# A change to a kernel

A Trainium2 kernel in Tile. Each change is traced through the code before it is run; then its result is given, and at the end why.

## The inputs

From the reference program:

~~~python
D_MODEL = 2048
BATCH = 1
SEQ = 512
DEPTH = 1
CHUNK = 64
HEAD_DIM = 128
N_HEADS_SB = 8
N_HEADS_FOX = 8
W_SB = N_HEADS_SB * HEAD_DIM
W_FOX = N_HEADS_FOX * HEAD_DIM
MIX_WIDTH = W_SB + W_FOX
IN_COLS = 3 * W_SB + 3 * W_FOX + N_HEADS_FOX
D_FF = 4 * D_MODEL
Q_BLOCK = 128
EPS = 1e-6
kernel_name = "hybrid_stickbreaking_fox_block"
_drawn_inputs = setup_inputs
def setup_inputs(seed: int = 0) -> dict:
    key = jax.random.key(seed)
    ks = jax.random.split(key, 12)
    f32 = jnp.float32
    x = jax.random.normal(ks[0], (BATCH, SEQ, D_MODEL), f32)
    g_attn = 1.0 + 0.05 * jax.random.normal(ks[1], (DEPTH, D_MODEL), f32)
    w_in = jax.random.normal(ks[2], (DEPTH, D_MODEL, IN_COLS), f32) * D_MODEL ** -0.5
    b_f = jax.random.uniform(ks[3], (DEPTH, N_HEADS_FOX), f32, 1.0, 4.0)
    g_out_sb = 1.0 + 0.05 * jax.random.normal(ks[4], (DEPTH, W_SB), f32)
    g_out_fox = 1.0 + 0.05 * jax.random.normal(ks[5], (DEPTH, W_FOX), f32)
    w_out = jax.random.normal(ks[6], (DEPTH, MIX_WIDTH, D_MODEL), f32) * MIX_WIDTH ** -0.5
    g_mlp = 1.0 + 0.05 * jax.random.normal(ks[7], (DEPTH, D_MODEL), f32)
    w_up = jax.random.normal(ks[8], (DEPTH, D_MODEL, D_FF), f32) * D_MODEL ** -0.5
    w_down = jax.random.normal(ks[9], (DEPTH, D_FF, D_MODEL), f32) * D_FF ** -0.5
    g_final = 1.0 + 0.05 * jax.random.normal(ks[10], (D_MODEL,), f32)
    return {"x": x, "g_attn": g_attn, "w_in": w_in, "b_f": b_f,
            "g_out_sb": g_out_sb, "g_out_fox": g_out_fox, "w_out": w_out,
            "g_mlp": g_mlp, "w_up": w_up, "w_down": w_down, "g_final": g_final}
def setup_inputs(seed=0):
    import zlib
    import numpy as np
    out = dict(_drawn_inputs(seed))
    spreads = {}
    factors = {}
    for name, (base, spread) in spreads.items():
        noise = np.random.default_rng([zlib.crc32(name.encode()), seed]).standard_normal(out[name].shape)
        drawn = base * np.exp(spread * noise) if base else spread * noise
        out[name] = __import__('jax').numpy.asarray(drawn.astype(out[name].dtype))
    for name, factor in factors.items():
        out[name] = (out[name] * factor).astype(out[name].dtype)
    return out
~~~

## The kernel

This version passes the check below. Parts that the changes do not touch are left out, as marked.

~~~python
from contextlib import ExitStack
import concourse.bass as bass
import concourse.tile as tile
from concourse import mybir
from concourse._compat import with_exitstack
from concourse.masks import make_identity
F32 = mybir.dt.float32
F32R = mybir.dt.float32r
AF = mybir.ActivationFunctionType
ALU = mybir.AluOpType
PSUM = bass.MemoryType.PSUM
P = 128
NT = 512
TB = NT // P
D = 2048
KC = D // P
NH = 8
DFF = 4 * D
EPS = 1e-6
SCALE = P ** -0.5
NEG = -1.0e30
WSB = NH * P
O1 = 6 * WSB
NU = DFF // P // 2
HEAD_AT = [33, 62, 96, 134, 163, 195, 230, 265, 294, 327, 362, 395.5, 419, 444, 468, 495]
TURN, WEIGH, SUM, VALUES_END = 22, 6, 7, 503
LEFT_AT = {1: 5, 6: 6, 2: 4, 5: 7, 3: 3, 7: 5, 4: 3}
OFF_Q = [896, 1024, 512, 0]
OFF_T = [0, 512, 1024, 896]
@with_exitstack
def block_kernel(ctx, tc, x, g_attn, w_in, b_f, g_out_sb, g_out_fox, w_out, g_mlp, w_up, w_down, g_final, y):
    nc = tc.nc
    pe, act, dve, pool, sp = nc.tensor, nc.scalar, nc.vector, nc.gpsimd, nc.sync
    x = x[0]
    y = y[0]
    w_in, w_out, w_up, w_down = w_in[0], w_out[0], w_up[0], w_down[0]
    cp = ctx.enter_context(tc.tile_pool(name="const", bufs=1))
    wp = ctx.enter_context(tc.tile_pool(name="w", bufs=3))
    cp.tile([P, 96], F32, name="pad0")
    pad = ctx.enter_context(tc.tile_pool(name="pad", bufs=1, side="right"))
    pad.tile([P, 120], F32, name="pad2")
    up_cm = tc.tile_pool(name="u", bufs=1, side="right")
    up = up_cm.__enter__()
    dp = ctx.enter_context(tc.tile_pool(name="dp", bufs=1, space=bass.MemoryType.DRAM))
    acc_cm = tc.tile_pool(name="acc", bufs=4, space=PSUM)
    acc = acc_cm.__enter__()
    lows, casts, loads = [None], [None], [None]
    def split(hi, lo, src, scale=None):
        if scale is None:
            ins = casts[0] = act.copy(hi, src)
            lows[0] = dve.tensor_tensor(lo, src, hi.bitcast(F32), op=ALU.subtract)
        else:
            ins = act.mul(hi, src, scale)
            dve.scalar_tensor_tensor(lo, src, scale, hi.bitcast(F32), op0=ALU.mult, op1=ALU.subtract)
        return ins
    more_parts, turn = [], [0]
    def hi_lo(n):
        turn[0] += 1
        i = turn[0] % (3 + len(more_parts))
        if i >= 3:
            return [w[:, :n] for w in more_parts[i - 3]()]
        return [wp.tile([P, 2 * NT], F32R, tag=f"w{c}", name=f"w{c}")[:, :n] for c in "hl"]
    def load_w(src, a, b):
        raw = wp.tile([P, a, b], F32, tag="wraw", name="wraw")
        src = src if isinstance(src, list) else [src]
        for i, r in enumerate(src):
            n = b // len(src)
            loads[0] = sp.dma_start(raw[:, :, i * n:(i + 1) * n], r)
        out = []
        per = min(a, 2 * NT // b)
        for i in range(0, a, per):
            hi, lo = (w.rearrange("p (a b) -> p a b", a=per) for w in hi_lo(per * b))
            split(hi, lo, raw[:, i:i + per, :])
            out += [(hi[:, j, :], lo[:, j, :]) for j in range(per)]
        return out
    def mm3(out, sh, sl, mh, ml, first, last):
        pe.matmul(out, sh, mh, start=first, stop=False, skip_group_check=True)
        pe.matmul(out, sh, ml, start=False, stop=False, skip_group_check=True)
        return pe.matmul(out, sl, mh, start=False, stop=last, skip_group_check=True)
    ends = {}
    def rsqrt(out, v, a, b):
        act.activation(a, v, AF.Ln)
        act.activation(a, a, AF.Exp, scale=-0.5)
        dve.scalar_tensor_tensor(b, a, -0.5, v, op0=ALU.mult, op1=ALU.mult)
        dve.tensor_tensor(b, b, a, op=ALU.mult)
        dve.scalar_tensor_tensor(out, b, 1.5, a, op0=ALU.add, op1=ALU.mult)
    def row_rstd(ss, name):
        v = cp.tile([P, TB], F32, name=name + "v")
        dve.tensor_reduce(v, ss, axis=mybir.AxisListType.X, op=ALU.add)
        dve.tensor_scalar(v, v, 1.0 / D, EPS, op0=ALU.mult, op1=ALU.add)
        a = cp.tile([P, TB], F32, name=name + "a")
        b = cp.tile([P, TB], F32, name=name + "b")
        rsqrt(v, v, a, b)
        return v
    def along_free(trp, r, wide):
        for t in range(TB):
            dve.tensor_copy(wide[:, t * P:(t + 1) * P], r[:, t:t + 1].to_broadcast([P, P]))
        ps = trp.tile([P, NT], F32, tag="tr", name="trb")
        for t in range(TB):
            pe.transpose(ps[:, t * P:(t + 1) * P], wide[:, t * P:(t + 1) * P], ident)
        return ps
    def u_tile(c):
        return tuple(up.tile([P, NT], F32R, tag=f"u{p}{c}", name=f"u{p}") for p in "hl")
    ident = cp.tile([P, P], F32, name="ident")
    make_identity(nc, ident)
    g_rows = cp.tile([KC, P], F32, name="g_rows")
    act.dma_start(g_rows, g_attn[0].rearrange("(h p) -> h p", p=P))
    act.preload_act_table_set("natural_log_exp_and_others")
    g_in = cp.tile([P, KC], F32, name="g_in")
    g_rest = cp.tile([P, KC + 2 * NH], F32, name="g_rest")
    g_up, g_sb, g_fx = g_rest[:, :KC], g_rest[:, KC:KC + NH], g_rest[:, KC + NH:]
    bf = cp.tile([P, NH], F32, name="bf")
    cp.tile([P, 16], F32, name="pad1")
    ss1 = cp.tile([P, TB, 4], F32, name="ss1")[:, :, :2]
    ss2 = cp.tile([P, TB, 4], F32, name="ss2")
    ss3 = cp.tile([P, TB, 4], F32, name="ss3")
    mixp_cm = tc.tile_pool(name="mix", bufs=1, side="right")
    mixp = mixp_cm.__enter__()
    X = [mixp.tile([P, 2 * TB, NT], F32, tag=f"x{i}", name="x") for i in range(2)]
    md = [dp.tile([P, NT], F32, name=f"md{h}") for h in range(2 * NH)]
    cd = dp.tile([NH, NT], F32, name="cd")
    td = [dp.tile([P, 3, KC // 2, P], F32, name=f"td{u}") for u in range(NU)]
    up_rows = w_up.rearrange("(a i p) f -> i p a f", i=2, p=P)
    early = [u for u in range(NU) if u % 2 == 0 or u in (1, 5, 21, 31)]
    tw = [[dp.tile([P, 4, 2, NT], F32, name=f"tw{c}{j}") for j in range(4)] for c in range(2)]
    order = [NH + h for h in (6, 7, 0, 1, 2, 3, 4, 5)] + list(range(NH))
    def out_rows(half, j, n):
        e = order[NH * half + 2 * j]
        return w_out[e * P:(e + 2) * P, n * NT:(n + 1) * NT].rearrange("(a p) c -> p a c", p=P)
# ... lines 130 to 132 left out
    def load_unit(k):
        kind, at_ = units[k]
        if kind == "up":
            r = mixp.tile([P, 3, KC // 2, P], F32, tag=f"x{k % 2}", name="sums")
            for j, (i, c) in enumerate(((0, 2 * at_), (0, 2 * at_ + 1), (1, 2 * at_ + 1))):
                sp.dma_start(r[:, j], up_rows[i][:, :, c * P:(c + 1) * P])
        else:
            c, j = at_
            r = mixp.tile([P, 4, 2, NT], F32, tag=f"x{k % 2}", name="wsums")
            for b, (half, n) in enumerate(((0, 2 * c), (0, 2 * c + 1), (1, 2 * c + 1), (1, 2 * c))):
                sp.dma_start(r[:, b], out_rows(half, j, n))
        raws[k] = r
    drops, raws, waiting = [0], {}, []
    def drip(low, load):
        drops[0] += 1
        with tc.issue_after(load.ins):
            if drops[0] == 2:
                load_unit(0)
                load_unit(1)
            if waiting and waiting[0][0] <= drops[0]:
                load_unit(waiting.pop(0)[1])
        i, j = divmod(drops[0] - 6, 3)
# ... lines 155 to 168 left out
    hp_cm = tc.tile_pool(name="hp", bufs=1)
    hp = hp_cm.__enter__()
    FP, LT = {}, {}
    with tc.tile_pool(name="att", bufs=1, side="right") as at:
        utri = at.tile([P, P], F32R, name="utri")
        onesr = at.tile([P, P], F32R, name="onesr")
        hH = hp.tile([P, KC, NT], F32R, name="hH")
        hL = hp.tile([P, KC, NT], F32R, name="hL")
        xq = x.rearrange("(t p) c -> p t c", p=P)
        def transpose_x(k, trp):
            c, i = divmod(k, 4)
            ps = trp.tile([P, NT], F32, tag="tr", name="tr")
            for t in range(TB):
                pe.transpose(ps[:, t * P:(t + 1) * P], X[c // 2][:, c % 2 * TB + t, i * P:(i + 1) * P], ident)
            return split(hH[:, k, :], hL[:, k, :], ps, g_in[:, k:k + 1])
        def accumulate_v(c0, m, steps, prepare=None, more=None):
            per = NT // m
            banks = [acc.tile([P, NT], F32, tag="acc", name="accv") for _ in range(2 if more is not None else TB // per)]
            if more is not None:
                banks += [more.tile([P, NT], F32, tag="more", name="accm") for _ in range(2)]
            ps = [banks[t // per][:, t % per * m:(t % per + 1) * m] for t in range(TB)]
            k1, held = 0, []
            for j, step in enumerate(steps):
# ... lines 192 to 196 left out
                if prepare is None:
                    drip(lows[0], loads[0])
                held += [(k0 + i, w[i]) for i in range(step)]
                if prepare is None and j == len(steps) - 2:
                    continue
                for t in range(TB):
                    ts = slice(t * P, (t + 1) * P)
                    for k, wk in held:
                        ends[t] = mm3(ps[t], hH[:, k, ts], hL[:, k, ts], *wk, k == 0 and t % per == 0, k == KC - 1)
# ... lines 206 to 208 left out
        def all_of(steps):
            while True:
                try:
                    next(steps)
                except StopIteration as e:
                    return e.value
        spares, raw_turn = [], [0]
        def out_piece(p, c, j):
            src = out_rows(p > 1, j, 2 * c + (p == 3)) if p < 4 else tw[c][j][:, {5: 0, 7: 1, 6: 2, 4: 3}[p]]
            raw_turn[0] += 1
            i = raw_turn[0] % (3 + len(spares))
            raw = wp.tile([P, 2, NT], F32, tag="wraw", name="wraw") if i < 3 else spares[i - 3]()
            loads[0] = sp.dma_start(raw, src)
            hi, lo = (wp.tile([P, 2, NT], F32R, tag=f"w{q}", name=f"w{q}") for q in "hl")
            split(hi, lo, raw)
            return hi, lo
        def left_tile(p, pool_):
            LT[p] = tuple(pool_.tile([P, NH, 2 * P], F32R, tag=f"f{q}{LEFT_AT[p]}", name=f"a{q}{p}") for q in "hl")
        def left(p, j, k=1):
            m0, m1 = late["mixed"]
            ks = slice(2 * j, 2 * (j + k))
            a11, a21, a12, a22 = (m[:, ks, i:i + 2 * P] for m in (m0, m1) for i in (0, 2 * P))
            s = late["s"][j] if p in (5, 6, 3) else None
            if p == 5:
                dve.tensor_tensor(s, a21, a22, op=ALU.add)
            if p == 6:
                dve.tensor_tensor(s, s, a11, op=ALU.subtract)
            if p == 7:
                dve.tensor_tensor(a21, a11, a21, op=ALU.subtract)
            if p == 3:
                dve.tensor_tensor(a12, a12, s, op=ALU.subtract)
            if p == 1 and j < 2:
                out = [at.tile([P, 2, 2 * P], F32R, tag=f"a{q}{j}", name=f"a{q}1") for q in "hl"]
                late[1, j] = out
            else:
                out = [LT[p][q][:, ks] for q in range(2)]
            split(*out, {1: a11, 2: a12, 5: s, 6: s, 3: a12, 7: a21, 4: a22}[p])
        def out_product(ps, p, c, js, start, stop, pieces={}):
            for j in js:
                hi, lo = pieces[j] if j in pieces else out_piece(p, c, j)
                for t in range(2):
                    ts = slice(t * P, (t + 1) * P)
                    for i in range(2):
                        k = 2 * j + i
                        ah, al = (w[:, i, ts] for w in late[1, j]) if (1, j) in late and p == 1 else (w[:, k, ts] for w in LT[p])
                        mm3(ps[t], ah, al, hi[:, i], lo[:, i], start and k == 0, stop and k == NH - 1)
                yield 12 * 0.2267
        def take_v(ps, pairs=1):
            vs = [tuple(at.tile([P, TB, 2 * P], F32R, tag=f"v{c}", name=f"v{c}", bufs=3) for c in "hl") for _ in range(pairs)]
            for t in range(TB):
                for i, (vh, vl) in enumerate(vs):
                    with tc.issue_after(ends[t | 1 if pairs == 1 else t].ins):
                        split(vh[:, t, :], vl[:, t, :], ps[t][:, i * 2 * P:(i + 1) * 2 * P], r1[:, t:t + 1])
            return vs
        def project_q(c0, c, rb, at_):
            ps = acc.tile([P, NT], F32, tag="acc", name="accq")
            step = 8
            for k0 in range(0, KC, step):
                w = load_w(w_in[k0 * P:(k0 + step) * P, c0:c0 + P].rearrange("(a p) c -> p a c", p=P), step, P)
                drip(lows[0], loads[0])
                for i in range(step):
                    k = k0 + i
                    mm3(ps, *w[i], hH[:, k, :], hL[:, k, :], k == 0, k == KC - 1)
                    if i % 2:
                        yield 6 * 0.2267
            f = at.tile([P, NT], F32, tag="uh4", name="qf")
            dve.tensor_tensor(f, ps, rb, op=ALU.mult)
            hi, lo = u_tile(c)
            split(hi, lo, f)
            U[at_] = hi, lo
        def wide(name, dt=F32):
            return at.tile([P, 1280], dt, tag=name, name=name)
        def scores(q, k):
            s = atp.tile([P, 1536], F32, tag="s", name="s")
            for i in (3, 2, 0, 1):
                n = (i + 1) * P
                qs = slice(i * P, (i + 1) * P)
                mm3(s[:, OFF_Q[i]:OFF_Q[i] + n], q[0][:, qs], q[1][:, qs], k[0][:, :n], k[1][:, :n], i != 0, True)
            return s[:, :1280]
        def rows(w):
            return [w[:, OFF_Q[i]:OFF_Q[i] + (i + 1) * P] for i in range(TB)]
        def causal(w, op, fill):
            for d, n in ((w[:, P:1280].rearrange("p (a b) -> p a b", b=384)[:, :, 256:], 3), (w[:, 896:1024], 1)):
                pool.affine_select(out=d, in_=d, compare_op=op, fill=fill, base=0,
                                   pattern=[[0, n], [-1, P]] if n > 1 else [[-1, P]], channel_multiplier=1)
        def weigh(h, hc, w, gv, here):
            pt = atp.tile([P, 1536], F32, tag="s", name="pt")
# ... lines 296 to 304 left out
            o = atp.tile([P, NT], F32, tag="o", name="o")
# ... lines 306 to 309 left out
            os_ = at.tile([P, NT], F32, tag="ul4", name="os")
            ra = at.tile([P, NT], F32, tag="uh5", name="ra")
# ... lines 312 to 318 left out
            q = atp.tile([P, NT], F32, tag="o", name="ssq")
# ... lines 320 to 345 left out
        def bias_of(h):
            cb = at.tile([P, NT], F32, tag="cb", name="cb", bufs=2)
            sp.dma_start(cb, cd[h:h + 1, :].to_broadcast([P, NT]))
            return cb
        def attend_fox(h, hc, here):
# ... lines 351 to 356 left out
            ml = at.tile([P, P], F32, tag="ml", name="ml")
# ... lines 358 to 369 left out
        late = {}
        def v_columns(h):
            return 2 * WSB + h * P if h < NH else o0 + 2 * WSB + (h - NH) * P
        with tc.tile_pool(name="tr0", bufs=2, space=PSUM) as trp:
            def columns(out, v, n):
                ps = trp.tile([P, NT], F32, tag="tr", name="trg")
                pe.transpose(ps[:, :n], v, ident[:n, :n])
                dve.tensor_copy(out, ps[:, :n])
            def column_vectors(out, *rows):
                n = sum(r.shape[0] for r in rows)
                v = at.tile([n, P], F32, tag="rows", name="rows")
                i = 0
                for r in rows:
                    act.dma_start(v[i:i + r.shape[0], :], r)
                    i += r.shape[0]
                columns(out, v, n)
            X_AT = {0: 1, 1: 1, 2: 2, 4: 2, 6: 2, 8: 4, 12: 4}
# ... lines 387 to 406 left out
            eps = at.tile([P, 1], F32, name="eps")
            pool.memset(eps, EPS)
            r1 = row_rstd(ss1, "r1")
            psr = along_free(trp, r1, at.tile([P, NT], F32, tag="uh4", name="rw"))
            rb = at.tile([P, NT], F32, name="rb")
            rbq = at.tile([P, NT], F32, name="rbq")
            act.copy(rb, psr)
            act.mul(rbq, psr, SCALE)
            s = at.tile([P, P], F32, tag="uh5", name="tri")
# ... lines 416 to 418 left out
            one = at.tile([P, P], F32, tag="ul5", name="one")
            pool.memset(one, 1.0)
            dve.tensor_copy(onesr, one)
        with tc.tile_pool(name="attp", bufs=1, space=PSUM) as atp:
            fl = at.tile([P, TB, NH], F32, name="fl")
            cq = at.tile([P, TB, NH], F32, name="cq")
            lf = at.tile([P, TB, 2 * NH], F32R, name="lf")
            fe = at.tile([P, TB, NH], F32, name="fe")
            for t in range(TB):
                dve.scalar_tensor_tensor(fl[:, t, :], ps[t][:, 2 * P:], r1[:, t:t + 1], bf, op0=ALU.mult, op1=ALU.add)
            V = dict(enumerate(take_v(ps)))
# ... lines 430 to 434 left out
            cps = atp.tile([P, TB, 2 * NH], F32, tag="o", name="cps")
# ... lines 436 to 441 left out
            def turn_bias():
                cT = atp.tile([P, NT], F32, tag="o", name="cT")
                for t in range(TB):
                    pe.transpose(cT[:NH, t * P:(t + 1) * P], cq[:, t, :], ident)
                ckT = at.tile([NH, NT], F32, tag="ckT", name="ckT")
                act.copy(ckT, cT[:NH])
                sp.dma_start(cd, ckT)
            U, CB = {}, {}
            def project(i):
                h = order[i]
                e = (o0 if h >= NH else 0) + h % NH * P
                yield from project_q(e, 2 * (i % 2), rbq, (i, 0))
                yield from project_q(e + WSB, 2 * (i % 2) + 1, rb, (i, 1))
            def values(*pairs):
                c = [v_columns(order[2 * i]) for i in pairs]
                c = c[:1] if c[-1] == c[0] + 2 * (len(c) - 1) * P else c
                n = len(pairs) * 2 * P
                ps = yield from accumulate_v(c, n, [2 * NT // n] * (KC * n // (2 * NT)))
                with tc.high_priority():
                    V.update(zip(pairs, take_v(ps, len(pairs))))
            def residual(h, n, tiles):
                for t in range(2):
                    sp.dma_start(tiles[t], xq[:, 2 * h + t, n * NT:(n + 1) * NT])
                return tiles
            def two(c, dt=F32):
                return [up.tile([P, NT], dt, tag=f"u{p}{c}", name="r") for p in "hl"]
            def load_mixed(k):
                sp.dma_start(late["mixed"][k // NH][:, k % NH, :], md[order[k]])
            def before_outputs():
                late["mixed"] = [mixp.tile([P, NH, NT], F32, tag=f"x{i}", name="mixed") for i in range(2)]
                for k in range(2 * NH - 4):
                    load_mixed(k)
                left(1, 0)
                left(1, 1)
            def first_outputs():
                for k in (2 * NH - 4, 2 * NH - 3):
                    load_mixed(k)
                hp_cm.__exit__(None, None, None)
                pool_ = ctx.enter_context(tc.tile_pool(name="form", bufs=1, reuse_waits="tile"))
                FP.update((p, pool_) for p in (5, 6, 7, 4))
                spares.append(lambda: at.tile([P, 2, NT], F32, tag="raw4", name="wraw"))
                left_tile(1, pool_)
                left(1, 2, 2)
                late["A"] = [[acc.tile([P, NT], F32, tag="acc", name="acca") for _ in range(2)] for c in range(2)]
                late[1, 1, 0], late[1, 1, 1] = (residual(0, 2 * c, two(2 + c)) for c in range(2))
                late["s"] = [w.rearrange("p (a b) -> p a b", a=2) for c in range(2) for w in two(c)]
                for p in (6, 2, 5):
                    left_tile(p, pool_)
                for c in range(2):
                    for j in range(4):
                        yield from out_product(late["A"][c], 1, c, [j], True, True)
                        if c == 0 and j < 3:
                            left(5, j)
                            left(6, j)
                    add(late[1, 1, c], late["A"][c])
                for c in range(2):
                    for j in range(3):
                        yield from out_product(late["A"][c], 6, c, [j], False, False)
                        if c == 0 and j == 0:
                            left(2, 0, 2)
                        if c == 0 and j == 1:
                            left(2, 2)
            def add(r, ps):
                for t in range(2):
                    dve.tensor_tensor(r[t], r[t], ps[t], op=ALU.add)
            def in_turn():
                for i in range(2 * NH):
                    yield from project(i)
                    if i in (2, 6, 10):
                        yield from values(i // 2, i // 2 + 1)
                before_outputs()
                yield from values(NH - 1)
                yield from first_outputs()
            def head(i):
                h = order[i]
                here = (lambda: late["mixed"][1][:, i - NH, :]) if i >= 2 * NH - 2 else None
                return (attend_fox if h >= NH else attend_sb)(h % NH, i, here)
            steps = [(HEAD_AT[0] - 9, 0, -2)]
# ... lines 520 to 527 left out
            def run(i, part):
                with tc.high_priority():
                    if part < -1:
                        turn_bias()
                    elif part < 0:
                        CB[i] = bias_of(order[i] - NH)
                    else:
                        next(heads[i], None)
# ... lines 536 to 543 left out
    form_b = ctx.enter_context(tc.tile_pool(name="formb", bufs=1, reuse_waits="tile"))
    FP.update((p, form_b) for p in (1, 2, 3))
    sm = ctx.enter_context(tc.tile_pool(name="sm", bufs=2, reuse_waits="tile"))
    hx = ctx.enter_context(tc.tile_pool(name="hx", bufs=1, reuse_waits="tile"))
    sga_cm = tc.tile_pool(name="sga", bufs=1, reuse_waits="tile")
    sgs = [sga_cm.__enter__()]
    xp_cm = tc.tile_pool(name="xp", bufs=1, reuse_waits="tile")
    xp = xp_cm.__enter__()
    xd = [dp.tile([P, TB, NT], F32, name=f"xd{n}") for n in range(4)]
    F = {p: [None, None] for p in range(1, 8)}
    def form_tile(p, c):
        F[p][c] = FP[p].tile([P, KC // 4, 2, 2 * P], F32R, tag=f"f{'hl'[c]}{p}", name=f"f{'hl'[c]}{p}")
    def form_part(p, n):
        pair = F[p][n // 2][:, 2 * (n % 2):2 * (n % 2) + 2]
        return pair[:, :, 0, :], pair[:, :, 1, :]
    def hidden_form(p, c, out, s):
        a11, a21, a12, a22 = (c[:, :, i, j:j + 2 * P] for i in range(2) for j in (0, 2 * P))
        if p == 5:
            dve.tensor_tensor(s, a21, a22, op=ALU.add)
        if p == 6:
            dve.tensor_tensor(s, s, a11, op=ALU.subtract)
        if p == 7:
            dve.tensor_tensor(a21, a11, a21, op=ALU.subtract)
        if p == 3:
            dve.tensor_tensor(a12, a12, s, op=ALU.subtract)
        split(*out, {1: a11, 2: a12, 5: s, 6: s, 4: a22, 7: a21, 3: a12}[p])
    A_ORDER = (1, 4, 5, 6, 2, 7, 3)
    H, trs = {}, {}
    def turn_block(h, n, r):
        for t in range(2):
            sp.dma_start(xd[n][:, 2 * h + t, :], r[t])
        for q in range(2):
            tr = trp.tile([P, 2, 2 * P], F32, tag="tr", name="tr1")
            for t in range(2):
                for i in range(2):
                    pe.transpose(tr[:, i, t * P:(t + 1) * P], r[t][:, (2 * q + i) * P:(2 * q + i + 1) * P], ident)
            for i in range(2):
                k = 2 * q + i
                act.mul(H[h][:, n, k, :], tr[:, i, :], g_up[:, 4 * n + k:4 * n + k + 1])
    def squares(h, n, r):
        for t in range(2):
            junk = xp.tile([P, NT], F32, tag="junk", name="junk2")
            act.activation(junk, r[t], AF.Square, accum_out=ss2[:, 2 * h + t, n:n + 1])
    def block_sides(n):
        return [H[h][:, n].rearrange("p (a i) t -> p a i t", i=2)[:, :, i] for i in range(2) for h in range(2)]
    def up_form(p, n):
        a11, a21 = (H[h][:, n].rearrange("p (a i) t -> p a i t", i=2)[:, :, 0] if h in H else None for h in range(2))
        a12, a22 = (H[h][:, n].rearrange("p (a i) t -> p a i t", i=2)[:, :, 1] if h in H else None for h in range(2))
        if p == 5:
            late["t", n] = xp.tile([P, 2, 2 * P], F32, tag="s12", name="s12")
# ... lines 594 to 601 left out
    def sides(n):
        return [H[h][:, n].rearrange("p (a i) t -> p a i t", i=2)[:, :, i] for i in range(2) for h in range(2)]
    def side(p, n):
        a11, a21, a12, a22 = sides(n)
        return {5: late["t", n] if p in (5, 6) else None, 6: late["t", n] if p in (5, 6) else None, 7: a21, 3: a12, 4: a22}[p]
    def to_sum(p, n):
        a11, a21, a12, a22 = sides(n)
        if p == 5:
            late["t", n] = xp.tile([P, 2, 2 * P], F32, tag="s12", name="s12")
            dve.tensor_tensor(late["t", n], a21, a22, op=ALU.add)
        if p == 6:
            dve.tensor_tensor(late["t", n], late["t", n], a11, op=ALU.subtract)
        if p == 3:
            dve.tensor_tensor(a12, a12, late["t", n], op=ALU.subtract)
        if p == 7:
            dve.tensor_tensor(a21, a11, a21, op=ALU.subtract)
    def to_high(p, n):
        act.copy(form_part(p, n)[0], side(p, n))
    def to_low(p, n):
        hi, lo = form_part(p, n)
        dve.tensor_tensor(lo, side(p, n), hi.bitcast(F32), op=ALU.subtract)
    pc_cm = tc.tile_pool(name="pc", bufs=4, space=PSUM, reuse_waits="tile")
    pc = pc_cm.__enter__()
    A = late["A"]
    spares[:] = [lambda q=q: hx.tile([P, 2, NT], F32, tag=f"hx{q}", name="wraw") for q in range(2)]
    def run_all(steps):
        for _ in steps:
            pass
    out_cm = tc.manual_schedule(engines={pe.engine})
    out_cm.__enter__()
    left(2, 3)
    left(5, 3)
    left(6, 3)
    C = [[pc.tile([P, NT], F32, tag="pc", name="accc") for _ in range(2)] for c in range(2)]
    left_tile(3, form_b)
    r11 = [late[1, 1, c] for c in range(2)]
    for c in range(2):
        for j in range(4):
            run_all(out_product(C[c], 2, c, [j], True, True))
            left(3, 2 * c + j // 2) if j % 2 else None
        add(r11[c], C[c])
    r22p = [sgs[0].tile([P, 2, 2, NT], F32, tag="c", name="r22")][0]
    r22 = [residual(1, 2 * c + 1, [r22p[:, c, t] for t in range(2)]) for c in range(2)]
    left_tile(7, FP[5])
    C = [[pc.tile([P, NT], F32, tag="pc", name="accc") for _ in range(2)] for c in range(2)]
    for c in range(2):
        for j in range(4):
            run_all(out_product(C[c], 5, c, [j], True, False))
            if j % 2:
                left(7, 2 * c + j // 2)
        add(r22[c], C[c])
    r12 = [residual(0, 2 * c + 1, two(c)) for c in range(2)]
    H[0] = mixp.tile([P, 4, 4, 2 * P], F32, tag="x0", name="h0")
    for c in range(2):
        run_all(out_product(C[c], 3, c, range(4), False, True))
        add(r12[c], C[c])
    left_tile(4, form_b)
    for c in range(2):
        run_all(out_product(A[c], 6, c, [3], False, False))
        left(4, 2 * c, 2)
        add(r12[c], A[c])
    H[1] = mixp.tile([P, 4, 4, 2 * P], F32, tag="x1", name="h1")
    pc_cm.__exit__(None, None, None)
    trp_cm = tc.tile_pool(name="tr1", bufs=2, space=PSUM, side="right", reuse_waits="tile")
# ... lines 666 to 669 left out
    for c in range(2):
        for j in range(4):
            run_all(out_product(A[c], 7, c, [j], False, False))
            if (c, j) in ((0, 0), (0, 1)):
                turn_block(0, 2 * j, r11[j])
# ... lines 675 to 709 left out
    GROUPS = [(0, 3), (3, 3)] + [(u, 4) for u in range(6, NU - 2, 4)]
    ufd, at_unit = {}, {}
    for u0, n in GROUPS:
        ufd[u0, n] = {p: dp.tile([P, 2, n, 2 * P], F32, name=f"ufd{p}_{u0}") for p in range(1, 8)}
        for j in range(n):
            at_unit[u0 + j] = (u0, n), j
    usd = [dp.tile([P, 2, 2, NT], F32, name=f"usd{u}") for u in range(2)]
    def first_raw(src):
        raw_turn[0] += 1
        i = raw_turn[0] % 5
        r = wp.tile([P, KC // 2, P], F32, tag="wraw", name="wq") if i < 3 else hx.tile([P, KC // 2, P], F32, tag=f"hx{i - 3}", name="wq")
        sp.dma_start(r, src)
        return r
    class Unit:
        def __init__(self, u):
            self.u = u
            first, last = (up_rows[i][:, :, 2 * u * P:2 * (u + 1) * P] for i in range(2))
            self.parts = {}
            if u < 2:
                self.raw, self.c = False, None
                self.b = {1: first_raw(first[:, :, :P]), 2: first_raw(last[:, :, :P])}
                return
            self.raw = u not in early
            self.b = {}
        def load_r(self):
            self.r = rw.tile([P, 2, KC // 2, P], F32, tag="rw", name="wu")
            u = self.u
            sp.dma_start(self.r[:, 0], up_rows[0][:, :, 2 * u * P:(2 * u + 1) * P])
            sp.dma_start(self.r[:, 1], up_rows[1][:, :, (2 * u + 1) * P:2 * (u + 1) * P] if self.raw else td[u][:, 2])
            self.b.update({1: self.r[:, 0], 6: self.r[:, 1]})
        def load_q(self):
            q = rw.tile([P, 2, KC // 2, P], F32, tag="rw", name="wu")
            u = self.u
            for j in range(2):
                sp.dma_start(q[:, j], up_rows[j][:, :, (2 * u + 1) * P:2 * (u + 1) * P] if self.raw else td[u][:, j])
            self.b.update({5: q[:, 0], 7: q[:, 1]})
        def load_wide(self):
            raw = rw.tile([P, KC // 2, 2 * P], F32, tag="rw", name="wu")
            u = self.u
            sp.dma_start(raw, up_rows[1][:, :, 2 * u * P:2 * (u + 1) * P])
            b21, b22 = (raw[:, :, j * P:(j + 1) * P] for j in range(2))
            self.b.update({2: b21, 3: b22, 4: b21})
        def raw_sum(self, p):
            if self.raw:
                a, b = {7: (7, 5), 5: (5, 1), 6: (6, 5)}[p]
                dve.tensor_tensor(self.b[p], self.b[a], self.b[b], op=ALU.subtract)
        def last_sum(self):
            dve.tensor_tensor(self.b[4], self.b[4], self.b[6], op=ALU.subtract)
        def open_banks(self):
            self.B, self.C, self.A = (ups.tile([P, NT], F32, tag=c, name=f"ps{c}") for c in "bca")
        def more(self, p):
            self.b[p] = first_raw(td[self.u][:, {5: 0, 7: 1, 6: 2}[p]])
        def others(self):
            u = self.u
            last = up_rows[1][:, :, 2 * u * P:2 * (u + 1) * P]
            raw = rw.tile([P, KC // 2, 2 * P], F32, tag="rw", name="wu")
            sp.dma_start(raw, last)
            b21, b22 = (raw[:, :, j * P:(j + 1) * P] for j in range(2))
            self.b.update({3: b22, 4: b21})
        def split_part(self, p):
            hi, lo = (w.rearrange("p (a b) -> p a b", b=P) for w in hi_lo(2 * NT))
            split(hi, lo, self.b[p])
            self.parts[p] = hi, lo
        def product(self, p):
            if p not in self.parts:
                self.split_part(p)
            self.multiply(p)
            self.close(p)
            if p == 3:
                self.square()
        def multiply(self, p):
            hi, lo = self.parts.pop(p)
            ps = {1: self.A, 6: self.A, 7: self.A, 4: self.A, 2: self.B, 5: self.C, 3: self.C}[p]
            for a in range(KC // 2):
                both = F[p][a // 4][:, a % 4].rearrange("p s c -> p (s c)")
                pe.matmul(ps, hi[:, a, :], both, start=a == 0 and p in (1, 2, 5), stop=False, skip_group_check=True)
            for a in range(KC // 2):
                pe.matmul(ps[:, :2 * P], lo[:, a, :], F[p][a // 4][:, a % 4, 0, :], start=False, stop=a == KC // 2 - 1, skip_group_check=True)
        def close(self, p):
            if p == 2:
                if self.u % 2 == 0:
                    hidden[0] = sgs[self.u // 2 % 2].tile([P, 2, 2, NT], F32, tag="c", name="c")
# ... lines 792 to 794 left out
            if p in (1, 6, 7):
                self.m = (sr if p == 6 else sm).tile([P, NT], F32, tag="m", name=f"s{p}", bufs=2 if p == 6 else 1)
# ... lines 797 to 801 left out
            def sums(out, m):
                dve.tensor_tensor(out, m[:, t1], m[:, t2], op=ALU.add)
# ... lines 804 to 815 left out
        def square(self):
            act.activation(self.c, self.c, AF.Relu)
            act.activation(self.c, self.c, AF.Square)
    def store_form(p, c, u):
        st = wp.tile([P, 2, 2, 2 * P], F32R, tag="wraw", name="st")
        hidden_form(p, c, (st[:, 0], st[:, 1]), c[:, :, 1, 2 * P:])
        (g0, j0), (g1, j1) = (at_unit[u + i] for i in range(2))
        if g0 == g1:
            sp.dma_start(ufd[g0][p][:, :, j0:j0 + 2, :], st.bitcast(F32))
        else:
            for i, (g, j) in enumerate(((g0, j0), (g1, j1))):
                sp.dma_start(ufd[g][p][:, :, j, :], st[:, :, i, :].bitcast(F32))
    def store_last(u, h):
        st = wp.tile([P, 2, NT], F32R, tag="wraw", name="su")
        split(st[:, 0], st[:, 1], hidden[0][:, u, h])
        sp.dma_start(usd[u][:, :, h, :], st.bitcast(F32))
    ORDER = (1, 5, 2, 6, 3, 7, 4)
    UF_AT = dict(zip(ORDER, (1, 5, 6, 2, 7, 4, 3)))
    SUM_AT = dict(zip(ORDER[1:], (1, 5, 6, 2, 7, 4)))
    QUADS = [[2, 3], [4, 7]]
    M, uf = {}, {}
    def x2(t, n):
        return M[QUADS[t // 2][n // 2]][:, t % 2, n % 2, :]
    def load_uf(p, group):
        uf[p] = FP[UF_AT[p]].tile([P, 2, group[1], 2 * P], F32R, tag=f"fh{UF_AT[p]}", name=f"uf{p}")
        sp.dma_start(uf[p].bitcast(F32), ufd[group][p])
    def load_b(group, db):
        u0, n = group
        rows_ = w_down[2 * u0 * P:2 * (u0 + n) * P].rearrange("(u s p) c -> s p u c", s=2, p=P)
        b = []
        for s in range(2):
            for j in range(2):
                t_ = rw.tile([P, n, NT], F32, tag="rw", name="wd")
                c0 = j * 2 * NT + db * NT
                sp.dma_start(t_, rows_[s][:, :, c0:c0 + NT])
                b.append(t_)
        return b
    def second(p, b, db, n, first):
# ... lines 854 to 862 left out
        src = {1: b11, 2: b21, 5: b11, 6: b11, 4: b21, 7: b12, 3: b22}[p]
        ps = M1[db] if p == 1 else dps.tile([P, 2, NT], F32, tag="dps", name="accd")
# ... lines 865 to 875 left out
        if first:
            if p not in M:
                M[p] = FP[SUM_AT[p]].tile([P, 2, 2, NT], F32, tag=f"fl{SUM_AT[p]}", name=f"m{p}")
# ... lines 879 to 881 left out
    def add_residual(p, db):
        t0, j = {2: (0, 0), 3: (0, 1), 4: (1, 0), 7: (1, 1)}[p]
        r = wp.tile([P, 2, NT], F32, tag="wraw", name="xr")
        sp.dma_start(r, xd[2 * j + db][:, 2 * t0:2 * t0 + 2, :])
        with tc.issue_after(casts[0].ins):
            for t in range(2):
                act.mul(r[:, t], r[:, t], v2[:, 2 * t0 + t:2 * t0 + t + 1])
        dve.tensor_tensor(M[p][:, :, db, :], M[p][:, :, db, :], r, op=ALU.add)
        if p == 7:
            dve.tensor_tensor(M[4][:, :, db, :], M[4][:, :, db, :], r, op=ALU.subtract)
    def parts_at(pool_, tag):
        t_ = pool_.tile([P, 2, 2 * NT], F32R, tag=tag, name="wx")
        return [t_[:, 0], t_[:, 1]]
    def parts_hx():
        return [hx.tile([P, 2 * NT], F32R, tag=f"hx{q}", name="wx") for q in range(2)]
# ... lines 897 to 900 left out
    def out_step(j):
        run_all(out_product(A[1], 4, 1, [j], False, True, ahead))
# ... lines 903 to 932 left out
    ups_cm = tc.tile_pool(name="ups", bufs=2, space=PSUM, reuse_waits="tile")
# ... lines 934 to 979 left out
    sgb_cm = tc.tile_pool(name="sgb", bufs=1, reuse_waits="tile")
    sgs.append(sgb_cm.__enter__())
    rw = ctx.enter_context(tc.tile_pool(name="rw", bufs=5, side="right", reuse_waits="tile"))
    sr_cm = tc.tile_pool(name="sr", bufs=2, side="right", reuse_waits="tile")
    sr = sr_cm.__enter__()
    mps_cm = tc.tile_pool(name="mps", bufs=1, space=PSUM, side="right", reuse_waits="tile")
    mps = mps_cm.__enter__()
    M1.append(mps.tile([P, 2, NT], F32, name="m1_0"))
    u0.others()
    u1.others()
    def store_next(k=1):
        for _ in range(k):
            if todo:
                store_form(*todo.pop(0))
    FORMS = [(0, 1, 0, 0, 0, 0), (1, 1, 1, 1, 1, 1)]
# ... lines 995 to 1016 left out
    for u in range(2, NU - 1):
# ... lines 1018 to 1061 left out
        if u == 3:
            v2 = cp.tile([P, TB], F32, name="v2")
            dve.tensor_reduce(v2, ss2, axis=mybir.AxisListType.X, op=ALU.add)
            dve.tensor_scalar(v2, v2, 1.0 / D, EPS, op0=ALU.mult, op1=ALU.add)
            ev = cp.tile([P, TB], F32, name="ev")
# ... lines 1067 to 1089 left out
    mps2_cm = tc.tile_pool(name="mps2", bufs=1, space=PSUM, side="right", reuse_waits="tile")
    M1.append(mps2_cm.__enter__().tile([P, 2, NT], F32, name="m1_1"))
    dps_cm = tc.tile_pool(name="dps", bufs=2, space=PSUM, reuse_waits="tile")
# ... lines 1093 to 1095 left out
    def last_weights(n, at_):
        raw = rw.tile([P, 4, NT], F32, tag="rw", name="wl")
        f = 2 * (NU - 2)
        sp.dma_start(raw, w_down[f * P:(f + 4) * P, n * NT:(n + 1) * NT].rearrange("(a p) c -> p a c", p=P))
        for u in range(2):
            t_ = at_[u]([P, 2, 2, NT], f"ws{n}_{u}")
            ws[n, u] = (t_[:, 0], t_[:, 1])
            split(t_[:, 0], t_[:, 1], raw[:, 2 * u:2 * u + 2, :])
    def in_form(p):
        return lambda shape, name: FP[UF_AT[p]].tile(shape, F32R, tag=f"fh{UF_AT[p]}", name=name)
    def last_hidden(u, *tiles):
        us[u] = []
        for i in range(2):
            t_ = tiles[i]([P, 2, NT], f"us{u}_{i}")
            sp.dma_start(t_.bitcast(F32), usd[u][:, :, i, :])
            us[u].append((t_[:, 0], t_[:, 1]))
# ... lines 1112 to 1114 left out
    for g, group in enumerate(GROUPS):
        last = g == len(GROUPS) - 1
        for db in range(2):
            if last and db == 1:
                in_w = lambda shape, name: wp.tile(shape, F32R, tag="wraw", name=name)
                last_hidden(0, in_w, in_w)
                last_weights(0, [lambda shape, name, i=i: spare.tile(shape, F32R, name=name) for i in range(2)])
# ... lines 1122 to 1132 left out
        if g == 1:
            sgb_cm.__exit__(None, None, None)
            sga_cm.__exit__(None, None, None)
            spare = ctx.enter_context(tc.tile_pool(name="spare", bufs=1, reuse_waits="tile"))
    last_low = lows[0]
    both = FP[UF_AT[1]].tile([P, 2, 2, NT], F32R, tag=f"fh{UF_AT[1]}", name="us1")
    last_hidden(1, *(lambda shape, name, i=i: both[:, i] for i in range(2)))
    def closing(db, *sums):
        for o, a, b_ in sums:
            dve.tensor_tensor(*(M1[db] if i == 1 else M[i][:, :, db, :] for i in (o, a, b_)), op=ALU.add)
    def last_product(t, n, pool_, tag):
        ts = slice(t * P, (t + 1) * P)
        ps = pool_.tile([P, NT], F32, tag=tag, name="acce")
        for i in range(4):
            wh, wl = ws[n, i // 2]
            mm3(ps, *(h[:, ts] for h in us[i // 2][i % 2]), wh[:, i % 2, :], wl[:, i % 2, :], i == 0, i == 3)
        ins = dve.tensor_tensor(x2(t, n), x2(t, n), ps, op=ALU.add)
        junk = spare.tile([P, NT], F32, tag="junk", name="junk3")
        act.activation(junk, x2(t, n), AF.Square, accum_out=ss3[:, t, n:n + 1])
        if (t, n) != (TB - 1, 3):
            pool.tensor_tensor(x2(t, n), x2(t, n), gf[:, n * NT:(n + 1) * NT], op=ALU.mult)
        return ins
    def last_row(t):
        v, a, b_ = (cp.tile([P, 1], F32, name=f"{c}3{t}") for c in "vab")
# ... lines 1157 to 1159 left out
        act.activation(a, a, AF.Exp, scale=-0.5)
# ... lines 1161 to 1189 left out
    tps = ctx.enter_context(tc.tile_pool(name="tps", bufs=4, space=PSUM, reuse_waits="tile"))
    acc = ctx.enter_context(tc.tile_pool(name="acc2", bufs=4, space=PSUM, reuse_waits="tile"))
    gf = FP[3].tile([P, D], F32, tag="fl3", name="gf")
# ... lines 1193 to 1206 left out
_INS = ["x", "g_attn", "w_in", "b_f", "g_out_sb", "g_out_fox", "w_out", "g_mlp", "w_up", "w_down", "g_final"]
_OUTS = [((1, 512, 2048), "float32")]
def kernel(**inputs):
# ... lines 1210 to 1216 left out
    for name in _INS:
        a = _np.ascontiguousarray(inputs[name])
        arrays[f"in_{name}_dram"] = a
        args.append(nc.dram_tensor(f"in_{name}_dram", a.shape, _mybir.dt.from_np(a.dtype), kind="ExternalInput").ap())
    for i, (shape, dtype) in enumerate(_OUTS):
        dt = _mybir.dt.from_np(_np.dtype(dtype))
        args.append(nc.dram_tensor(f"out_{i}_dram", shape, dt, kind="ExternalOutput").ap())
# ... lines 1224 to 1229 left out
~~~

## The check

Each version is built for the chip and then run in the instruction-level simulator with its race detector on. The run must end, and the outputs must be finite and agree with the reference within bounds. A version can fail by a data race, a semaphore race, a deadlock, NaN or inf, wrong values, a read of memory that it has not written, or a refusal by the build. The simulator fills memory that was never written with NaN and refuses most reads of bytes that still belong to an earlier tile. Tile gives a tile its slot at its first write; tiles of one tag take their slots in the order in which the code first writes them, while other ready work may be reordered; a deadlock over slots is found when the kernel is built.

## Change 1, to the kernel above

~~~diff
--- before.py
+++ after.py
@@ -44,14 +44,14 @@
     dp = ctx.enter_context(tc.tile_pool(name="dp", bufs=1, space=bass.MemoryType.DRAM))
     acc_cm = tc.tile_pool(name="acc", bufs=4, space=PSUM)
     acc = acc_cm.__enter__()
-    lows, casts, loads = [None], [None], [None]
+    lows, casts, loads, scaled = [None], [None], [None], []
     def split(hi, lo, src, scale=None):
         if scale is None:
             ins = casts[0] = act.copy(hi, src)
             lows[0] = dve.tensor_tensor(lo, src, hi.bitcast(F32), op=ALU.subtract)
         else:
             ins = act.mul(hi, src, scale)
-            dve.scalar_tensor_tensor(lo, src, scale, hi.bitcast(F32), op0=ALU.mult, op1=ALU.subtract)
+            scaled[:] = ins, dve.scalar_tensor_tensor(lo, src, scale, hi.bitcast(F32), op0=ALU.mult, op1=ALU.subtract)
         return ins
     more_parts, turn = [], [0]
     def hi_lo(n):
@@ -76,8 +76,7 @@
     def mm3(out, sh, sl, mh, ml, first, last):
         pe.matmul(out, sh, mh, start=first, stop=False, skip_group_check=True)
         pe.matmul(out, sh, ml, start=False, stop=False, skip_group_check=True)
-        return pe.matmul(out, sl, mh, start=False, stop=last, skip_group_check=True)
-    ends = {}
+        pe.matmul(out, sl, mh, start=False, stop=last, skip_group_check=True)
     def rsqrt(out, v, a, b):
         act.activation(a, v, AF.Ln)
         act.activation(a, a, AF.Exp, scale=-0.5)
@@ -202,7 +201,7 @@
                 for t in range(TB):
                     ts = slice(t * P, (t + 1) * P)
                     for k, wk in held:
-                        ends[t] = mm3(ps[t], hH[:, k, ts], hL[:, k, ts], *wk, k == 0 and t % per == 0, k == KC - 1)
+                        mm3(ps[t], hH[:, k, ts], hL[:, k, ts], *wk, k == 0 and t % per == 0, k == KC - 1)
                     yield len(held) * 3 * (m / 2400 + 0.0133)
                 held = []
             return ps
@@ -224,12 +223,15 @@
             return hi, lo
         def left_tile(p, pool_):
             LT[p] = tuple(pool_.tile([P, NH, 2 * P], F32R, tag=f"f{q}{LEFT_AT[p]}", name=f"a{q}{p}") for q in "hl")
+        def left_after(*what):
+            with tc.issue_after(casts[0].ins), tc.issue_after(lows[0].ins):
+                left(*what)
         def left(p, j, k=1):
             m0, m1 = late["mixed"]
             ks = slice(2 * j, 2 * (j + k))
             a11, a21, a12, a22 = (m[:, ks, i:i + 2 * P] for m in (m0, m1) for i in (0, 2 * P))
             s = late["s"][j] if p in (5, 6, 3) else None
-            if p == 5:
+            if p == 5 and j == 3:
                 dve.tensor_tensor(s, a21, a22, op=ALU.add)
             if p == 6:
                 dve.tensor_tensor(s, s, a11, op=ALU.subtract)
@@ -257,8 +259,7 @@
             vs = [tuple(at.tile([P, TB, 2 * P], F32R, tag=f"v{c}", name=f"v{c}", bufs=3) for c in "hl") for _ in range(pairs)]
             for t in range(TB):
                 for i, (vh, vl) in enumerate(vs):
-                    with tc.issue_after(ends[t | 1 if pairs == 1 else t].ins):
-                        split(vh[:, t, :], vl[:, t, :], ps[t][:, i * 2 * P:(i + 1) * 2 * P], r1[:, t:t + 1])
+                    split(vh[:, t, :], vl[:, t, :], ps[t][:, i * 2 * P:(i + 1) * 2 * P], r1[:, t:t + 1])
             return vs
         def project_q(c0, c, rb, at_):
             ps = acc.tile([P, NT], F32, tag="acc", name="accq")
@@ -473,6 +474,10 @@
                     load_mixed(k)
                 left(1, 0)
                 left(1, 1)
+                late["s"] = [w.rearrange("p (a b) -> p a b", a=2) for c in range(2) for w in two(c)]
+                for j in range(3):
+                    m0, m1 = late["mixed"]
+                    dve.tensor_tensor(late["s"][j], m0[:, 2 * j:2 * j + 2, 2 * P:], m1[:, 2 * j:2 * j + 2, 2 * P:], op=ALU.add)
             def first_outputs():
                 for k in (2 * NH - 4, 2 * NH - 3):
                     load_mixed(k)
@@ -481,26 +486,25 @@
                 FP.update((p, pool_) for p in (5, 6, 7, 4))
                 spares.append(lambda: at.tile([P, 2, NT], F32, tag="raw4", name="wraw"))
                 left_tile(1, pool_)
-                left(1, 2, 2)
+                with tc.issue_after(scaled[0].ins), tc.issue_after(scaled[1].ins):
+                    left(1, 2, 2)
                 late["A"] = [[acc.tile([P, NT], F32, tag="acc", name="acca") for _ in range(2)] for c in range(2)]
                 late[1, 1, 0], late[1, 1, 1] = (residual(0, 2 * c, two(2 + c)) for c in range(2))
-                late["s"] = [w.rearrange("p (a b) -> p a b", a=2) for c in range(2) for w in two(c)]
                 for p in (6, 2, 5):
                     left_tile(p, pool_)
                 for c in range(2):
                     for j in range(4):
                         yield from out_product(late["A"][c], 1, c, [j], True, True)
-                        if c == 0 and j < 3:
-                            left(5, j)
-                            left(6, j)
+                        if j < 3:
+                            left_after(6 if c else 5, j)
                     add(late[1, 1, c], late["A"][c])
                 for c in range(2):
                     for j in range(3):
                         yield from out_product(late["A"][c], 6, c, [j], False, False)
-                        if c == 0 and j == 0:
-                            left(2, 0, 2)
-                        if c == 0 and j == 1:
-                            left(2, 2)
+                        if c == 1 and j == 0:
+                            left_after(2, 0, 2)
+                        if c == 1 and j == 1:
+                            left_after(2, 2)
             def add(r, ps):
                 for t in range(2):
                     dve.tensor_tensor(r[t], r[t], ps[t], op=ALU.add)
@@ -630,15 +634,17 @@
     out_cm = tc.manual_schedule(engines={pe.engine})
     out_cm.__enter__()
     left(2, 3)
-    left(5, 3)
-    left(6, 3)
     C = [[pc.tile([P, NT], F32, tag="pc", name="accc") for _ in range(2)] for c in range(2)]
     left_tile(3, form_b)
     r11 = [late[1, 1, c] for c in range(2)]
     for c in range(2):
         for j in range(4):
             run_all(out_product(C[c], 2, c, [j], True, True))
-            left(3, 2 * c + j // 2) if j % 2 else None
+            if c == 1 and j == 0:
+                left_after(5, 3)
+                left_after(6, 3)
+            if j % 2:
+                left_after(3, 2 * c + j // 2)
         add(r11[c], C[c])
     r22p = [sgs[0].tile([P, 2, 2, NT], F32, tag="c", name="r22")][0]
     r22 = [residual(1, 2 * c + 1, [r22p[:, c, t] for t in range(2)]) for c in range(2)]
@@ -648,7 +654,7 @@
         for j in range(4):
             run_all(out_product(C[c], 5, c, [j], True, False))
             if j % 2:
-                left(7, 2 * c + j // 2)
+                left_after(7, 2 * c + j // 2)
         add(r22[c], C[c])
     r12 = [residual(0, 2 * c + 1, two(c)) for c in range(2)]
     H[0] = mixp.tile([P, 4, 4, 2 * P], F32, tag="x0", name="h0")
~~~

### Trace

1. The diff, in order.
- `split` now records the scaled pair in `scaled`: the `act.mul` and the `scalar_tensor_tensor`. No memory moves.
- `mm3` returns nothing, `ends` goes, and `accumulate_v` stops storing into it.
- New `left_after` wraps `left` in two `issue_after` blocks, on `casts[0]` and `lows[0]`.
- `left` forms s for p=5 only when j == 3.
- `take_v` drops its `issue_after(ends[...])`.
- `before_outputs` now makes `late["s"]` (tags uh0, ul0, uh1, ul1) and adds halves of the mixed tiles into s for j = 0, 1, 2.
- `first_outputs` puts `left(1, 2, 2)` behind `scaled`, loses the `late["s"]` line, splits the left(5)/left(6) calls over c = 0 and c = 1, and moves the left(2) calls to c = 1.
- In the tail, `left(5, 3)` and `left(6, 3)` move into the product-2 loop at c = 1, j = 0. The left(3) and left(7) calls use `left_after`.

2. `scaled` and `left_after`. Is either list empty when used? `scaled` is filled by every scaled `split`, for instance in `transpose_x` and `take_v`. `values(NH - 1)` ends with `take_v` immediately before `first_outputs`, so both entries exist. `casts[0]` and `lows[0]` are set by each unscaled split, and `out_piece` calls one before every `left_after`. The edges run from an already traced instruction to later ones on its own engine, so they point forward and by themselves make no cycle.

3. `ends` removed. Does a printed line still use it? The printed uses were the `accumulate_v` store and the `take_v` block, and both go. The dropped `issue_after` in `take_v` gave no wait: the split still reads `ps[t]`, written by the matmuls, so Tile carries that dependency. Part of `accumulate_v` is left out and is not guessed at.

4. The s tiles' slots. Tags u0 and u1 were last taken by `project(14)`, since `2 * (i % 2)` is 0 for i = 14. `project(15)` takes tags 2 and 3. Can `two(0)` and `two(1)` come too early? Each projection costs 2·16·3·0.2267 ≈ 21.8, so sixteen make about 348. Three calls of two pairs add 192·0.2267 ≈ 43.5 each, giving about 479 at `before_outputs`. `HEAD_AT[14]` is 468, so the first step of head 14 is placed earlier. In any case a first write waits for the old tile's release. The bodies of the attend functions are partly left out; nothing printed makes a cycle.

5. The new adds, as formulas. `left` has a21 = m0[:, ks, 256:512] and a22 = m1[:, ks, 256:512]. The added line computes m0[:, 2j:2j+2, 2P:] + m1[:, 2j:2j+2, 2P:] into `late["s"][j]`, which is the same sum. Each s is viewed as [P, 2, 256] and the operands are [P, 2, 256], F32 in SBUF; the shapes agree and VectorE may do it.

6. Who writes those operands before the read? `before_outputs` makes both mixed tiles afresh and runs `for k in range(2 * NH - 4)`, which is k = 0..11. `load_mixed(k)` writes `late["mixed"][k // NH][:, k % NH, :]`. So m0 receives rows 0..7 (k = 0..7), and m1 receives rows 0..3 (k = 8..11).
- Trip j = 0 reads m0 rows 0, 1 and m1 rows 0, 1 (k = 8, 9): written.
- Trip j = 1 reads m0 rows 2, 3 and m1 rows 2, 3 (k = 10, 11): written.
- Trip j = 2 reads m0 rows 4, 5, written, and m1 rows 4, 5, which are k = 12 and 13.

7. Does anything else write m1 rows 4 and 5 first? The `here` lambda gives `late["mixed"][1][:, i - NH, :]` only for i >= 14, so rows 6 and 7. Rows 4 and 5 come only from `for k in (2 * NH - 4, 2 * NH - 3): load_mixed(k)` in `first_outputs`, which `in_turn` runs after `before_outputs()` and after `yield from values(NH - 1)`. Hence the j = 2 add is traced before the DMAs for k = 12 and 13. Tile then sees a read followed by a write, and makes the loads wait for the add; no dependency makes the add wait for the loads. The slot of tag x1 previously held an `X` tile and the `sums`/`wsums` tiles, so the bytes belong to an earlier tile and were never written under the new one. The read is wrong on every schedule.

8. Was this safe before? Formerly `left(5, 2)` made this sum inside `first_outputs`, below both `load_mixed` calls, so the move itself opens the fault. The two old calls in `before_outputs`, `left(1, 0)` and `left(1, 1)`, read only m0 rows 0..3.

9. The reordered left(5)/left(6). At c = 0, `left_after(5, j)` for j = 0..2 splits s; at c = 1, `left_after(6, j)` subtracts a11 from the same s and splits it. The subtraction follows the p=5 reads in trace order, so Tile orders it. Product 6 for j = 0..2 begins after both c passes, so LT[6] rows 0..5 are written by then.

10. The moved left(2) calls. They write LT[2] rows 0..3 and 4, 5; `left(2, 3)` writes 6, 7 before product 2. They read a12 before any left(3) alters it. That closes.

11. The tail. `left_after(5, 3)` now forms s[3] at c = 1, j = 0, and `left_after(6, 3)` subtracts next. `left(3, 3)` is called at c = 1, j = 3, so s[3] is final. left(3, 0), (3, 1) and (3, 2) use sums whose p=6 step is already traced. left(7) alters a21 only afterwards, when left(5, 3) has read it. Product 5 and `A` product 6 with j = 3 come later still. `residual(0, ..., two(c))` retakes tags u0 and u1 after left(3, 3). No fault here.

12. Weighing. The moved and split calls keep their order, and the edges point forward. The one fault is certain: the third trip of the new loop reads rows 4 and 5 of the second mixed tile before anything writes them. The simulator should stop at that read before any value reaches an output, so a NaN or a wrong output ranks behind it. The forecast is a read of memory that the new tile has not written.

Verdict before the run: it reads memory that it has not written, or goes out of bounds (chance of passing: 3 in 100).

### Result

The version read memory that it had not written, or went out of bounds.

~~~text
RuntimeError: Attempt to read data for sbuf tensor mixed_4990 (id: 588) accessed memory that's potentially conflicting with
  - sums_4688 (line 135, id: 551)
~~~

## Trying a fix

Steps 6 and 7 found this fault: `mixed_4990` is the new tile, and `sums_4688` the earlier tile that `load_unit` put in its slot. The sum for j = 2 has to follow both late loads; `left(5, 2)` already does, and keeps the other two sums early.

~~~diff
--- before.py
+++ after.py
@@ -232,5 +232,5 @@
             a11, a21, a12, a22 = (m[:, ks, i:i + 2 * P] for m in (m0, m1) for i in (0, 2 * P))
             s = late["s"][j] if p in (5, 6, 3) else None
-            if p == 5 and j == 3:
+            if p == 5 and j >= 2:
                 dve.tensor_tensor(s, a21, a22, op=ALU.add)
             if p == 6:
@@ -476,5 +476,5 @@
                 left(1, 1)
                 late["s"] = [w.rearrange("p (a b) -> p a b", a=2) for c in range(2) for w in two(c)]
-                for j in range(3):
+                for j in range(2):
                     m0, m1 = late["mixed"]
                     dve.tensor_tensor(late["s"][j], m0[:, 2 * j:2 * j + 2, 2 * P:], m1[:, 2 * j:2 * j + 2, 2 * P:], op=ALU.add)
~~~

The early loop now reads only rows 0 to 3 of both mixed tiles, loaded by k = 0 to 11. `left_after(5, 2)` forms the third sum after the loads of k = 12 and 13, before `left_after(6, 2)` subtracts. No tile or byte is added. The add gains two forward issue edges, harmless by themselves. A remaining risk is a slot or ordering fault hidden by the first read, as part of the attend code is left out. Chance of passing: 88 in 100.

The patched version passed the check.

The pass confirms that the third sum, formed after both late loads, closes the fault; it was not run on a chip. The patch cures it and gives up only that sum's early place. "gains two forward issue edges" is false: the add runs on VectorE, so only the edge on `lows[0]` reaches it, as `casts[0]` is a ScalarE copy. An explicit add below both `load_mixed` calls in `first_outputs` would also serve.

## Why change 1 failed

The deciding rule, the simulator refuses most reads of a tile's bytes that were not first written under that tile, comes from the check's description, the code's order and the message. Before the change, `left(5, 2)` formed this sum below both `load_mixed` calls, and that order protected it. A chip would be harmed too: by the code, stale bytes would enter s[2], which feeds products 5, 6 and 3 (not run).

The trace in hindsight. The forecast was right, and steps 6 and 7 decided it; they hold. Step 7 names the earlier `sums`/`wsums` owner, and the message confirms `sums`. Step 12's "keep their order" is false taken across the calls: `left_after(6, 0)` now follows `left_after(5, 1)` and `left_after(5, 2)`, and `left_after(5, 3)` now follows `left_after(3, 0)` and `left_after(3, 1)`. For each j the order 5, 6, 3 still holds, so this does no harm. Step 4 left the attend bodies open and step 3 part of `accumulate_v`; since the patched version keeps the early s tiles and the dropped `ends`, its pass settles both for the check, not for the chip.

To carry over. When sums are hoisted above a point where the remaining rows of a tile are loaded, list the rows loaded by then and compare them with the rows that each trip of the hoisted loop reads, in every operand.
